# A change to a kernel

A Trainium2 kernel in Tile. Each change is traced through the code before it is run; then its result is given, and at the end why.

## The inputs

From the reference program:

~~~python
D_MODEL = 1024
BATCH = 1
SEQ = 512
DEPTH = 1
HEAD_DIM = 64
N_HEADS_A = 8
N_KV_A = 2
GROUP_A = N_HEADS_A // N_KV_A
N_HEADS_B = 8
WINDOW = 128
WIN_BLOCK = 128
T5_BUCKETS = 32
T5_MAX_DIST = 128
GRID_W = 64
NA_ROWS = 8
NA_COLS = 16
PEER_HEADS = 8
PEER_KEYS = 128
N_EXPERTS = PEER_KEYS * PEER_KEYS
PEER_QDIM = 256
PEER_HALF = PEER_QDIM // 2
PEER_TOPK = 16
PEER_CHUNK = 128
EPS = 1e-6
NEG = -1e30
W_QA = N_HEADS_A * HEAD_DIM
W_KVA = N_KV_A * HEAD_DIM
W_B = N_HEADS_B * HEAD_DIM
D_MIX = W_QA + W_B
D_IN = W_QA + 2 * W_KVA + 3 * W_B
IN_SPLITS = [W_QA, W_QA + W_KVA, W_QA + 2 * W_KVA, W_QA + 2 * W_KVA + W_B, W_QA + 2 * W_KVA + 2 * W_B]
A_Q_HEADS = 8
A_KV_HEADS = 2
A_GROUP = A_Q_HEADS // A_KV_HEADS
B_HEADS = 4
B_V_DIM = 2 * HEAD_DIM
A_Q = A_Q_HEADS * HEAD_DIM
A_KV = A_KV_HEADS * HEAD_DIM
B_QK = B_HEADS * 2 * HEAD_DIM
B_V = B_HEADS * B_V_DIM
MIX_WIDTH = A_Q + B_V
IN_WIDTH = A_Q + 2 * A_KV + 2 * B_QK + B_V
D_FF = 4 * D_MODEL
ROPE_THETA = 10000.0
def setup_inputs(seed=0):
    out = dict(first_inputs(seed))
    for name, value in second_inputs(seed + 1).items():
        if name != "x":
            out[name + "_2"] = value
    return out
def setup_inputs(seed=0):
    import zlib
    import numpy as np
    out = dict(_drawn_inputs(seed))
    spreads = {}
    factors = {'norm1_g': 4.501,
     'sink_a': 8.0,
     'out_norm_a': 4.168,
     'out_norm_b': 4.125,
     'a_q_norm_g_2': 8.0,
     'a_k_norm_g_2': 8.0,
     'b_q_norm_g_2': 5.29,
     'b_k_norm_g_2': 7.051,
     'lambda_q1_2': 5.926,
     'lambda_k1_2': 4.593,
     'lambda_q2_2': 4.564,
     'lambda_k2_2': 8.0}
    for name, (base, spread) in spreads.items():
        noise = np.random.default_rng([zlib.crc32(name.encode()), seed]).standard_normal(out[name].shape)
        drawn = base * np.exp(spread * noise) if base else spread * noise
        out[name] = __import__('jax').numpy.asarray(drawn.astype(out[name].dtype))
    for name, factor in factors.items():
        out[name] = (out[name] * factor).astype(out[name].dtype)
    return out
~~~

## The kernel

This version passes the check below. Parts that the changes do not touch are left out, as marked.

~~~python
from contextlib import ExitStack
import numpy as np
import concourse.bass as bass
import concourse.tile as tile
from concourse import mybir
F32 = mybir.dt.float32
F32R = mybir.dt.float32r
F16 = mybir.dt.float16
U32 = mybir.dt.uint32
I32 = mybir.dt.int32
AF = mybir.ActivationFunctionType
ALU = mybir.AluOpType
AX = mybir.AxisListType
PSUM = bass.MemoryType.PSUM
P = 128
T = 512
D = 1024
KD = 8
EPS = 1e-6
NEG = -1e30
ROWS, COLS = 8, 64
NCH = 128
GRP = 8
NPRE = 44
def _groups():
    pre, fresh = [list(range(*r, 2)) for r in ((0, NPRE), (NPRE, NCH))]
    ngrp, out = NCH // GRP, []
    for g in range(ngrp):
        n = 1 if g == 0 else (len(pre) + ngrp - g - 1) // (ngrp - g)
        pairs = [pre.pop(0) for _ in range(n)]
        pairs += [fresh.pop(0) for _ in range(GRP // 2 - n)]
        out.append([c + j for c in pairs for j in range(2)])
    assert not pre and not fresh
    return out
GROUPS = _groups()
RSQRT_SEED = float(0x5F3759DF)
BOFF = [0, 2, 5, 8, 10]
GSC = 2.0 ** 15
BAND = [(0, 2), (0, 3), (1, 4), (2, 4)]
VEC_COLS = {
    "b_ada": (0, 48), "norm1_g": (48, 8), "norm2_g": (56, 8), "final_g": (64, 8),
    "attn_norm_g_2": (72, 8), "mlp_norm_g_2": (80, 8), "out_norm_a": (88, 4),
    "out_norm_b": (92, 4), "sink_a": (96, 8), "b_subln_g_2": (104, 1),
}
NVEC = 105
def build(tc, a, out, stop=None, tap=None):
    nc = tc.nc
    PE, V, S, G = nc.tensor, nc.vector, nc.scalar, nc.gpsimd
    ld = nc.sync.dma_start
    st = nc.scalar.dma_start
    cnt = [0]
    def nm(s):
        cnt[0] += 1
        return f"{s}_{cnt[0]}"
    def taps(name, ap):
        if tap and name in tap:
            st(tap[name], ap)
    def f(ap):
        return ap.bitcast(F32)
    def bc(ap, axis, shape):
        return ap.unsqueeze(axis).broadcast_to(shape)
    with (
        tc.tile_pool(name="const", bufs=1) as cp,
        tc.tile_pool(name="act", bufs=1) as actp,
        tc.tile_pool(name="w", bufs=1) as wp,
        tc.tile_pool(name="ps", bufs=2, space=PSUM) as pp,
        tc.tile_pool(name="dr", bufs=1, space=bass.MemoryType.DRAM) as dp,
    ):
        phase = [None]
        PSB = {"mm": 2, "S": 3, "T": 2, "O": 1}
        def psum(tag="mm"):
            return pp.tile([P, T], F32, name=nm("p" + tag), tag=tag, bufs=PSB[tag])
        TB = {"sq": 2, "nt": 2, "ot": 2, "g": 2, "acc": 2}
        pools = {}
        def scoped(key, **kw):
            es = ExitStack()
            pools[key] = es.enter_context(tc.tile_pool(name=nm(key), **kw))
            return es
        def big(name="g"):
            tag = name if name in TB else "g"
            return pools["tmp"].tile([P, T], F32, name=nm(name), tag=tag, bufs=TB[tag])
        def small(name, n=4):
            return cp.tile([P, n], F32, name=nm(name), tag=f"sm{n}", bufs=4 if n == 16 else 12)
        def tmp(name, shape=(P, T), dt=F32, bufs=2):
            return phase[0].tile(list(shape), dt, name=nm(name), tag=name, bufs=bufs)
        ident = cp.tile([P, P], F32, name="ident")
        ones = cp.tile([P, P], F32, name="ones")
        vec = cp.tile([P, NVEC], F32, name="vec")
        rowv = cp.tile([P, 8, 64], F32, name="rowv")
        ada = cp.tile([P, 48], F32, name="ada")
        xt = cp.tile([P, KD, T], F32, name="xt")
        ah = actp.tile([P, KD, T], F32R, name="ah")
        al = actp.tile([P, KD, T], F32R, name="al")
        def vcol(name):
            o, n = VEC_COLS[name]
            return vec[:, o:o + n]
        def rawtile():
            return wp.tile([P, 1024], F32, name=nm("wr"), tag="wr", bufs=3)
        def wtile():
            return wp.tile([P, 1024], F32R, name=nm("w"), tag="w", bufs=6)
        def load_split(src, dst=None):
            raw = rawtile()
            hi, lo = dst or (wtile(), wtile())
            ld(raw, src)
            S.copy(hi, raw)
            G.tensor_tensor(lo, raw, f(hi), op=ALU.subtract)
            return hi, lo
        def mm3(ps, wh, wl, xh, xl, first, last):
            PE.matmul(ps, wh, xh, start=first, stop=False)
            PE.matmul(ps, wh, xl, start=False, stop=False)
            PE.matmul(ps, wl, xh, start=False, stop=last)
        firsts = []
        def start(srcs, ws=None):
            ws = ws or [load_split(s) for s in srcs]
            ps, done = [], []
            def go(order=range(KD)):
                if not ps:
                    ps.extend(psum(t) for t in ("mm", "mm", "S", "O")[:len(ws)])
                for k in order:
                    c = slice(k * P, (k + 1) * P)
                    for (hi, lo), p in zip(ws, ps):
                        mm3(p, hi[:, c], lo[:, c], ah[:, k], al[:, k], not done, len(done) == KD - 1)
                    done.append(k)
                if len(done) == KD:
                    firsts.extend(ps)
            return go
        def linear_t(src, tag="mm", queued=True):
            if firsts and queued:
                return firsts.pop(0)
            hi, lo = load_split(src)
            ps = psum(tag)
            for k in range(KD):
                c = slice(k * P, (k + 1) * P)
                mm3(ps, hi[:, c], lo[:, c], ah[:, k], al[:, k], k == 0, k == KD - 1)
            return ps
        def to_rows(ps):
            sb = big("cp")
            S.copy(sb, ps)
            pr = psum("mm")
            for t in range(4):
                PE.transpose(pr[:, t * P:(t + 1) * P], sb[:, t * P:(t + 1) * P], ident)
            return pr
        def rsqrt(y, v, scale, src=None):
            V.tensor_scalar(v, v if src is None else src, scale, EPS, op0=ALU.mult, op1=ALU.add)
            V.tensor_scalar(y.bitcast(I32), v.bitcast(I32), 1, None, op0=ALU.logical_shift_right)
            V.tensor_scalar(y.bitcast(I32), y.bitcast(I32), -1.0, RSQRT_SEED, op0=ALU.mult, op1=ALU.add)
            t = small("nr", max(8, v.shape[1]))[:, :v.shape[1]]
            for _ in range(3):
                V.scalar_tensor_tensor(t, y, -0.5, y, op0=ALU.mult, op1=ALU.mult)
                V.tensor_tensor(t, t, v, op=ALU.mult)
                V.scalar_tensor_tensor(y, t, 1.5, y, op0=ALU.add, op1=ALU.mult)
        class Sums:
            def __init__(self, n, acc=None, tile=None, scale=None):
                self.n, self.i, self.acc = n, 0, acc or (lambda: big("acc"))
                self.tile = tile or (lambda: big("sq"))
                self.scale = scale
            def add(self, x):
                kw = {} if self.scale is None else {"scale": self.scale[:, self.i:self.i + 1]}
                if self.i == 0:
                    self.acc = self.acc()
                sq = self.acc if self.i == 0 else self.tile()
                S.activation(sq, x, AF.Square, **kw)
                self.i += 1
                if self.i == self.n:
                    self.last = sq
                elif self.i > 1:
                    G.tensor_tensor(self.acc, sq, self.acc, op=ALU.add)
            def columns(self):
                parts = [self.acc] if self.n == 1 else [self.acc, self.last]
                ps = psum("T")
                for t in range(4):
                    for j, p in enumerate(parts):
                        PE.matmul(ps[:, t * P:(t + 1) * P], p[:, t * P:(t + 1) * P], ones,
                                  start=j == 0, stop=j == len(parts) - 1)
                return ps.rearrange("p (t n) -> p t n", t=4)[:, :, 0]
        def spread(y):
            dg = big("dg")
            ps = psum("T")
            for t in range(4):
                c = slice(t * P, (t + 1) * P)
                V.tensor_scalar(dg[:, c], ident, y[:, t:t + 1], None, op0=ALU.mult)
                PE.matmul(ps[:, c], ones, dg[:, c], start=True, stop=True)
            return ps
        def rstd_of(sums, dim):
            v, y = small("v"), small("y")
            rsqrt(y, v, 1.0 / dim, sums.columns())
            return spread(y)
        def rstd(tiles, dim):
            sums = Sums(len(tiles))
            for x in tiles:
                sums.add(x)
            return rstd_of(sums, dim)
        def split_to(k, src, bias=None, pool=False):
            if bias is None:
                S.copy(ah[:, k], src)
                (G if pool else V).tensor_tensor(al[:, k], src, f(ah[:, k]), op=ALU.subtract)
            elif pool:
                S.activation(src, src, AF.Identity, bias=bias)
                S.copy(ah[:, k], src)
                G.tensor_tensor(al[:, k], src, f(ah[:, k]), op=ALU.subtract)
            else:
                S.activation(ah[:, k], src, AF.Identity, bias=bias)
                V.scalar_tensor_tensor(al[:, k], src, bias, f(ah[:, k]), op0=ALU.add, op1=ALU.subtract)
        def norm_k(k, gcol, rr, shift=None):
            t = big("nt")
            V.scalar_tensor_tensor(t, xt[:, k], gcol[:, k:k + 1], rr, op0=ALU.mult, op1=ALU.mult)
            split_to(k, t, None if shift is None else shift[:, k:k + 1], k % 2 == 1)
        def norm_to_act(gcol, rr, shift=None):
            for k in range(KD):
                norm_k(k, gcol, rr, shift)
        def unperm(ap):
            return ap.rearrange("p (c r) -> p r c", r=ROWS)
        def plain(ap):
            return ap
        def evac_q(pool, ps_rows, view, scale):
            qs = pool.tile([P, T], F32R, name=nm("qs"), tag="qs", bufs=4)
            src = view(ps_rows)
            o = lambda ap: ap.rearrange("p (r c) -> p r c", r=ROWS) if view is unperm else ap
            S.activation(o(qs[0:64]), src, AF.Copy, scale=scale)
            V.scalar_tensor_tensor(o(qs[64:128]), src, scale, o(f(qs[0:64])), op0=ALU.mult, op1=ALU.subtract)
            return qs
        def evac_k(pool, ps_rows, view, tag="ks", bufs=8):
            k1 = pool.tile([P, T], F32R, name=nm("k1"), tag=tag, bufs=bufs)
            k2 = pool.tile([P, T], F32R, name=nm("k2"), tag=tag, bufs=bufs)
            src = view(ps_rows)
            o = lambda ap: ap.rearrange("p (r c) -> p r c", r=ROWS) if view is unperm else ap
            S.copy(o(k1[0:64]), src)
            V.tensor_tensor(o(k1[64:128]), src, o(f(k1[0:64])), op=ALU.subtract)
            S.copy(k2[64:128], f(k1[0:64]))
            V.tensor_copy(k2[0:64], f(k1[64:128]))
            return k1, k2
        def split_v(vst, ps):
            src = ps.rearrange("p (t h d) -> p t h d", t=4, d=64)
            S.copy(vst[:, :, :, 0], src)
            V.tensor_tensor(vst[:, :, :, 1], src, f(vst[:, :, :, 0]), op=ALU.subtract)
        def diag(col):
            d = phase[0].tile([P, P], F32, name=nm("diag"), tag="diag", bufs=4)
            G.tensor_tensor(d, ident, col.broadcast_to([P, P]), op=ALU.mult)
            return d
        def pv_out(po, dst, perm):
            t = big("ot")[0:64]
            S.copy(t, po[64:128])
            i0, i1 = po[0:64], t
            if perm:
                i0 = i0.rearrange("p (r c) -> p r c", r=ROWS)
                i1 = i1.rearrange("p (r c) -> p r c", r=ROWS)
                dst = unperm(dst)
            V.tensor_tensor(dst, i0, i1, op=ALU.add)
        def residual(src, xsrc, gate=None, acc=None, r=None, each=None):
            for n in range(KD):
                x = big("xr")
                ld(x, xsrc[:, n])
                ps = linear_t(src[n])
                if gate is None:
                    V.scalar_tensor_tensor(x, x, vcol("final_g")[:, n:n + 1], r, op0=ALU.mult, op1=ALU.mult)
                    V.tensor_tensor(xt[:, n], ps, x, op=ALU.add)
                else:
                    ins = V.scalar_tensor_tensor(xt[:, n], ps, gate[:, n:n + 1], x, op0=ALU.mult, op1=ALU.add)
                if acc is not None:
                    acc.add(xt[:, n])
                if each is not None:
                    with tc.issue_after(ins.ins):
                        each(n)
        V.memset(ones, 1.0)
        st(ident, a["ident"])
        st(vec, a["vecs"])
        st(rowv, a["rowv"])
        shift1, scale1, gate1 = ada[:, 0:8], ada[:, 8:16], ada[:, 16:24]
        shift2, scale2, gate2 = ada[:, 24:32], ada[:, 32:40], ada[:, 40:48]
        def ada_unit(jt, raw, silu, pool=False):
            ld(raw, a["w_ada"][jt])
            if pool:
                G.tensor_tensor(raw, raw, silu, op=ALU.mult)
                S.activation(raw, raw, AF.Copy, accum_out=ada[:, jt:jt + 1])
            else:
                V.tensor_tensor_reduce(raw, raw, silu, scale=1.0, scalar=0.0, op0=ALU.mult, op1=ALU.add,
                                       accum_out=ada[:, jt:jt + 1])
        def ada_bias(cols):
            V.tensor_tensor(ada[:, cols], ada[:, cols], vcol("b_ada")[:, cols], op=ALU.add)
        tmp_scope = scoped("tmp", bufs=2)
        with tc.tile_pool(name="b1", bufs=1) as bp:
            phase[0] = bp
            ca = bp.tile([P, D], F32, name="ca")
            ld(ca, a["c"])
            S.activation(ca, ca, AF.Silu)
            cd = dp.tile([P, D], F32, name="cd")
            st(cd, ca)
            pt = [[bp.tile([P, 2, 3, 256], F32R, name=f"pt{i}{j}") for j in "hl"] for i in range(2)]
            vsb = bp.tile([P, 4, 8, 2, 64], F32R, name="vsb")
            def spare(n):
                return bp.tile([P, 10 * P], F32, name=nm("ar"), tag=("s", "bb")[n % 2], bufs=2)[:, :D]
            acc = Sums(KD)
            for k in range(KD):
                if k % 2 == 0:
                    ld(xt[:, k:k + 2], a["x"][:, k:k + 2])
                acc.add(xt[:, k])
            rr = rstd_of(acc, D)
            w1 = a["w_in"]
            wv = vsb.rearrange("p t h s d -> p (t h s d)")
            gm = cp.tile([P, 8], F32, name="gm1")
            ws = []
            for k in range(KD):
                for j in range(2):
                    ada_unit(k + 8 * j, spare(j), ca, j == 0 and k % 2 == 1)
                if k < 4:
                    ws.append(load_split(w1[(4, 5, 0, 1)[k]], (wv[:, :1024], wv[:, 1024:2048]) if k == 3 else None))
                ada_bias(slice(k, k + 9, 8))
                V.scalar_tensor_tensor(gm[:, k:k + 1], scale1[:, k:k + 1], 1.0, vcol("norm1_g")[:, k:k + 1],
                                       op0=ALU.add, op1=ALU.mult)
                norm_k(k, gm, rr, shift1)
            start(None, ws)()
            taps("h1h", f(ah))
            taps("h1l", f(al))
            for pr in pt:
                for p_ in pr:
                    G.memset(f(p_[:, 0, 2, 0:P]), 0.0)
                    G.memset(f(p_[:, 1, 0, P:2 * P]), 0.0)
            o = xt
            place = [(0, 0), (1, 0), (2, 0), (0, 256)]
            def soft(qs, kk, bias, sink):
                mx, den, rd = small("mx"), small("den"), small("rd")
                pss = [psum("S") for _ in range(3)]
                st_ = bp.tile([P, 10 * P], F32, name=nm("s"), tag="s", bufs=2)
                sl = []
                for qt in range(4):
                    k0, k1 = BAND[qt]
                    b_, o_ = place[qt]
                    n = (k1 - k0) * P
                    ps = pss[b_][:, o_:o_ + n]
                    for j in range(2):
                        PE.matmul(ps, qs[:, qt * P:(qt + 1) * P], kk[j][:, k0 * P:k1 * P], start=j == 0, stop=j == 1)
                    s = st_[:, BOFF[qt] * P:BOFF[qt + 1] * P]
                    V.tensor_tensor_reduce(s, ps, bias(qt), scale=1.0, scalar=-3e38,
                                           op0=ALU.add, op1=ALU.max, accum_out=mx[:, qt:qt + 1])
                    sl.append(s)
                if sink is None:
                    V.tensor_scalar(mx, mx, -1.0, None, op0=ALU.mult)
                else:
                    V.tensor_scalar(mx, mx, sink, -1.0, op0=ALU.max, op1=ALU.mult)
                for qt in range(4):
                    S.activation(sl[qt], sl[qt], AF.Exp, bias=mx[:, qt:qt + 1], accum_out=den[:, qt:qt + 1])
                if sink is not None:
                    es = small("es")
                    S.activation(es, mx, AF.Exp, bias=sink)
# ... lines 345 to 378 left out
            vsa = bp.tile([P, 4, 2, 2, 64], F32R, name="vsa")
            split_v(vsa, vtp)
            def proj_a(i):
                qps = linear_t(w1[i])
                qss = [evac_q(bp, qps[64 * j:64 * j + 64], unperm, 0.125) for j in range(2)]
                return [(0, i, j, qss[j], ks[(2 * i + j) // 4]) for j in range(2)]
            def proj_b(i):
                vtp = to_rows(linear_t(w1[14 + i]))
                split_v(vsb[:, :, 2 * i:2 * i + 2], vtp)
                qps = linear_t(w1[6 + i])
                qss = [evac_q(bp, qps[64 * j:64 * j + 64], plain, 0.125) for j in range(2)]
                kps = linear_t(w1[10 + i])
                kss = [evac_k(bp, kps[64 * j:64 * j + 64], plain) for j in range(2)]
                return [(1, i, j, qss[j], kss[j]) for j in range(2)]
            def front(hd):
                kind, i, j, qs, kk = hd
                h = 2 * i + j
                if kind == 0:
                    bt = bp.tile([P, 3 * P], F32, name=nm("ba"), tag="ba", bufs=2)
                    ld(bt, a["bias_a"][h])
                    return soft(qs, kk, lambda qt: bt[:, (BAND[qt][0] - qt + 1) * P:(BAND[qt][1] - qt + 1) * P],
                                vcol("sink_a")[:, h:h + 1])
                bt = bp.tile([P, 10 * P], F32, name=nm("bb"), tag="bb", bufs=2)
                ld(bt, a["bias_b"][h])
                return soft(qs, kk, lambda qt: bt[:, BOFF[qt] * P:BOFF[qt + 1] * P], None)
            def back(hd, sm):
                kind, i, j, _, _ = hd
                h = 2 * i + j
                vst = (lambda kt: vsb[:, kt, h]) if kind else (lambda kt: vsa[:, kt, h // 4])
                mix(sm, vst, pt[h % 2], o[64 * j:64 * j + 64, 4 * kind + i], kind == 0)
                if j == 1:
                    (acc_a, acc_b)[kind].add(o[:, 4 * kind + i])
                if j == 1:
                    ada_unit(16 + i + 4 * kind, rawtile(), ca)
            def out_norm(acc, g0, gn):
                rr = rstd_of(acc, 512)
                for k in range(4):
                    t = big("nt")
                    V.scalar_tensor_tensor(t, o[:, g0 + k], vcol(gn)[:, k:k + 1], rr, op0=ALU.mult, op1=ALU.mult)
                    split_to(g0 + k, t, None, k % 2 == 1)
# ... lines 419 to 444 left out
            def ada_pair(n):
                for j in range(2):
                    ada_unit(24 + 2 * n + j, spare(j), ca)
# ... lines 448 to 453 left out
        gm = cp.tile([P, 8], F32, name="gm2")
# ... lines 455 to 459 left out
        gd = dp.tile([16, P, NCH * 32], F32, name="gd")
        zd = dp.tile([NPRE, P, T], F32, name="zd")
        z_scope = scoped("z", bufs=1)
        def ztile():
            return pools["z"].tile([P, T], F32, name=nm("z"), tag="z", bufs=4)
        def sumtile():
            return pools["x"].tile([P, T], F32, name=nm("s"), tag="s", bufs=3)
        def xtile():
            return pools["x"].tile([P, 1024], F32R, name=nm("wx"), tag="wx", bufs=5)
        tmats = {}
        def fast_scopes():
            t_scope, x_scope = scoped("t", bufs=1), scoped("x", bufs=1)
            for n in "hl":
                tmats[n] = pools["t"].tile([P, 4, 4, 256], F32R, name=nm("t" + n), tag="t" + n)
            return t_scope, x_scope
        def t_operands(k):
            th, tl = tmats["h"], tmats["l"]
            b1, b2 = sumtile(), sumtile()
            t4 = f(xtile()).rearrange("p (i t) -> p i t", i=4)
            V.tensor_tensor(b1, f(ah[:, k]), f(al[:, k]), op=ALU.add)
            V.tensor_tensor(b2, f(ah[:, k + 4]), f(al[:, k + 4]), op=ALU.add)
            V.tensor_tensor(t4[:, 0], b1[:, 256:], b1[:, :256], op=ALU.subtract)
            V.tensor_tensor(t4[:, 1], b2[:, 256:], t4[:, 0], op=ALU.subtract)
            V.tensor_tensor(t4[:, 2], b2[:, 256:], b1[:, 256:], op=ALU.subtract)
            V.tensor_tensor(t4[:, 3], t4[:, 1], b2[:, :256], op=ALU.subtract)
            S.copy(th[:, k], t4)
            V.tensor_tensor(tl[:, k], t4, f(th[:, k]), op=ALU.subtract)
        def fast_pair(src, c, act, out):
            r0, r1 = rawtile(), f(xtile())
            ld(r0, src[c])
            ld(r1, src[c + 1])
            half = lambda t, i: t[:, 512 * i:512 * i + 512].rearrange("p (a b) -> p a b", a=2)
            a11, a12, a21, a22 = half(r0, 0), half(r0, 1), half(r1, 0), half(r1, 1)
            s1, s2, s4, s3 = [sumtile().rearrange("p (a b) -> p a b", a=2) for _ in range(4)]
            bmat = lambda kh, tj: [(t[:, 4 * kh:4 * kh + 4, 256 * tj:256 * tj + 256]) for t in (ah, al)]
            tmat = lambda i: [t[:, :, i - 1] for t in (tmats["h"], tmats["l"])]
            lft, rgt = slice(0, 256), slice(256, 512)
            def product(a, b, ps, w):
                wv = w.rearrange("p (i a b) -> p i a b", i=2, a=2)
                hi, lo = wv[:, 0], wv[:, 1]
                S.copy(hi, a)
                G.tensor_tensor(lo, a, f(hi), op=ALU.subtract)
                for k in range(4):
                    wh, wl = w[:, k * P:(k + 1) * P], w[:, 512 + k * P:512 + (k + 1) * P]
                    PE.matmul(ps, wh, b[0][:, k], start=k == 0, stop=False)
                    PE.matmul(ps, wh, b[1][:, k], start=False, stop=False)
                    PE.matmul(ps, wl, b[0][:, k], start=False, stop=k == 3)
            V.tensor_tensor(s1, a21, a22, op=ALU.add)
            V.tensor_tensor(s2, s1, a11, op=ALU.subtract)
            p16 = psum("T")
            product(a11, bmat(0, 0), p16[:, lft], wtile())
            V.tensor_tensor(s4, a12, s2, op=ALU.subtract)
            V.tensor_tensor(s3, a11, a21, op=ALU.subtract)
            product(s2, tmat(2), p16[:, rgt], xtile())
            q = pools["z"].tile([P, 3, 256], F32, name=nm("q"), tag="q", bufs=2)
            u2 = pools["z"].tile([P, 256], F32, name=nm("u2"), tag="u2", bufs=1)
            S.copy(q[:, 0], p16[:, lft])
            V.tensor_tensor(u2, q[:, 0], p16[:, rgt], op=ALU.add)
            p57 = psum("S")
            product(s1, tmat(1), p57[:, lft], wtile())
            product(s3, tmat(3), p57[:, rgt], xtile())
            V.tensor_tensor(q[:, 1:3], p57.rearrange("p (i t) -> p i t", i=2), bc(u2, 1, [P, 2, 256]), op=ALU.add)
            z1 = ztile()
            V.tensor_tensor(z1[:, rgt], q[:, 2], p57[:, lft], op=ALU.add)
            p23 = psum("S")
            product(a12, bmat(1, 0), p23[:, lft], wtile())
            product(s4, bmat(1, 1), p23[:, rgt], xtile())
            z0 = q[:, 0:2].rearrange("p i t -> p (i t)")
            V.tensor_tensor(z0, z0, p23, op=ALU.add)
            act(z0)
            out(c, z0)
            p4 = psum("T")
            product(a22, tmat(4), p4[:, lft], wtile())
            V.tensor_tensor(z1[:, lft], q[:, 2], p4[:, lft], op=ALU.subtract)
            act(z1)
            out(c + 1, z1)
        def plain_z(c, tag="mm"):
            z = ztile()
            S.activation(z, linear_t(a["u"][c], tag, False), AF.Gelu_apprx_tanh)
            return z
        def pre():
            for c in range(NPRE):
                st(zd[c], plain_z(c))
                yield
        pre = pre()
        with tc.tile_pool(name="tk", bufs=1) as kp:
            ee = [kp.tile([P, 4, 8, 16], F32, name=f"ee{i}") for i in range(3)]
            iot = kp.tile([P, P, 2], F16, name="iot")
# ... lines 548 to 550 left out
            io16 = kp.tile([P, 8, 2], F16, name="io16")
            V.tensor_copy(io16, iot[:, 0:16, 0].rearrange("p (a j) -> p a j", j=2))
            SH = (P, 2, 4, 16)
            HK = (P, 8, 16)
            def flat(ap):
                return ap.rearrange("p h t k -> p (h t) k")
# ... lines 557 to 618 left out
            with tc.tile_pool(name="qy", bufs=1) as yp:
                phase[0] = yp
                vv = yp.tile([P, 2, 8, 4, 16], F32, name="vv")
                ii = yp.tile([P, 2, 8, 4, 16], U32, name="ii")
                def sub_keys():
                    skh, skl = [], []
                    for g in range(2):
                        raw = rawtile()
                        hi = yp.tile([P, 8, P], F32R, name=f"skh{g}")
                        lo = yp.tile([P, 8, P], F32R, name=f"skl{g}")
# ... lines 629 to 636 left out
                for hh in range(16):
# ... lines 638 to 641 left out
                    ytile = lambda n, shape=(P, T), dt=F32, bufs=2: yp.tile(list(shape), dt, name=nm(n), tag=n, bufs=bufs)
                    qh, ql = ytile("qh", dt=F32R), ytile("ql", dt=F32R)
                    S.copy(qh, ps)
                    V.tensor_tensor(ql, ps, f(qh), op=ALU.subtract)
                    ps2 = psum("T")
                    mm3(ps2, skh[hh // 8][:, hh % 8], skl[hh // 8][:, hh % 8], qh, ql, True, True)
                    sT = ytile("sT", bufs=1)
                    S.copy(sT, ps2)
                    ps3 = psum("T")
                    for t in range(4):
                        PE.transpose(ps3[:, t * P:(t + 1) * P], sT[:, t * P:(t + 1) * P], ident)
                    sc = ytile("sc", (P, 4, P))
                    S.copy(sc.rearrange("p t n -> p (t n)"), ps3)
                    for t in range(4):
                        s2 = ytile("sc2", (P, P), bufs=1)
                        v8, i8 = vv[:, half, h, t], ii[:, half, h, t]
                        V.max(v8[:, 0:8], sc[:, t])
                        V.max_index(i8[:, 0:8], v8[:, 0:8], sc[:, t])
                        V.match_replace(s2, v8[:, 0:8], sc[:, t], -3e38)
                        V.max(v8[:, 8:16], s2)
                        V.max_index(i8[:, 8:16], v8[:, 8:16], s2)
                    next(pend, None)
                    if hh % 2 == 0:
# ... lines 665 to 671 left out
            with tc.tile_pool(name="gg", bufs=2) as gp:
                phase[0] = gp
                silu = gp.tile([P, D], F32, name="silu", bufs=1)
                ld(silu, cd)
                for tt in range(4):
                    pst = psum("T")
                    for j in range(3):
                        PE.transpose(pst[:, j * P:(j + 1) * P], ee[j][:, tt].rearrange("p h k -> p (h k)"), ident)
                    e1t, e2t, gh, gl = (tmp(n, (P, P), dt=F16, bufs=1 if n == "gl" else 2) for n in ("e1t", "e2t", "gh", "gl"))
                    S.copy(e1t, pst[:, 0:P])
                    S.copy(e2t, pst[:, P:2 * P])
                    S.activation(gh, pst[:, 2 * P:3 * P], AF.Copy, scale=GSC)
                    V.scalar_tensor_tensor(gl, pst[:, 2 * P:3 * P], GSC, gh, op0=ALU.mult, op1=ALU.subtract)
                    for sub in range(4):
                        gev = gp.tile([P, P, 32], F32, name=nm("gev"), tag="gev")
                        for q in range(2):
                            t0 = sub * 32 + q * 16
                            sh = [P, 8, P, 2]
                            lt, rh, rl = (gp.tile(sh, F16, name=nm(n), tag=n) for n in ("lt", "rh", "rl"))
                            i4 = bc(iot, 1, sh)
                            pr = lambda ap: bc(ap[:, t0:t0 + 16].rearrange("p (a j) -> p a j", j=2), 2, sh)
                            V.tensor_tensor(lt, i4, pr(e1t), op=ALU.is_equal)
                            V.tensor_tensor(rl, i4, pr(e2t), op=ALU.is_equal)
# ... lines 695 to 697 left out
                            for w in range(4):
                                pg = psum("S")
                                for j in range(4):
                                    tk = 4 * w + j
                                    oo = pg[:, j * P:(j + 1) * P]
                                    lw = lt[:, tk // 2, :, tk % 2]
                                    PE.matmul(oo, lw, rh[:, tk // 2, :, tk % 2], start=True, stop=False)
                                    PE.matmul(oo, lw, rl[:, tk // 2, :, tk % 2], start=False, stop=True)
                                c0 = q * 16 + 4 * w
                                S.activation(gev[:, :, c0:c0 + 4], pg.rearrange("p (t e) -> p e t", t=4),
                                             AF.Copy, scale=1.0 / GSC)
                        if sub % 2:
                            ada_unit(40 + 2 * tt + sub // 2, gp.tile([P, D], F32, name=nm("ar"), tag="ar"), silu)
                        st(gd[4 * tt + sub], gev.rearrange("p e t -> p (e t)"))
                ada_bias(slice(40, 48))
                for _ in pre:
                    pass
        if stop == "tk":
            with tc.tile_pool(name="dbg", bufs=2) as bp:
                for b in range(16):
                    g = bp.tile([P, NCH * 32], F32, name=nm("g"), tag="g")
                    ld(g, gd[b])
                    st(tap["gd"][b], g)
            return
        def down(ats, src, gate, done=None):
            na = len(ats)
            half = 3 * na // 4
            def run(ps, w, cs):
                for c in cs:
                    q = slice(c * P, (c + 1) * P)
                    mm3(ps, w[0][:, q], w[1][:, q], *ats[c], c == 0, c == na - 1)
            for n in range(KD):
                if n == 0:
                    ws = [load_split(src[n]) for n in range(2)]
                    pss = [psum(), psum()]
                    for cs in (range(half), range(half, na)):
                        for ps, w in zip(pss, ws):
                            run(ps, w, cs)
                if n < 2:
                    ps = pss[n]
                else:
                    w, ps = load_split(src[n]), psum()
                    run(ps, w, range(na))
                if gate is None:
                    V.tensor_tensor(xt[:, n], ps, xt[:, n], op=ALU.add)
                else:
                    V.scalar_tensor_tensor(xt[:, n], ps, gate[:, n:n + 1], xt[:, n], op0=ALU.mult, op1=ALU.add)
                if done is not None:
                    done(n)
        xd = dp.tile([P, KD, T], F32, name="xd")
        def final_sums(n):
            st(xd[:, n], xt[:, n])
            acc1.add(xt[:, n])
            acc2.add(xt[:, n])
        t_scope, x_scope = fast_scopes()
        acc1, acc2 = [Sums(KD, sumtile, ztile, s) for s in (None, vcol("final_g"))]
        with tc.tile_pool(name="pe", bufs=1) as ep:
            phase[0] = ep
            def gate_pair(c):
                gt = ep.tile([P, 16, 2, 32], F32, name=nm("gt"), tag="gt", bufs=2)
                ld(gt.rearrange("p b e t -> p b (e t)"), gd[:, :, c * 32:(c + 2) * 32].rearrange("b p w -> p b w"))
                return gt
            def gated(z, gt, j):
                r3 = lambda ap: ap.rearrange("p (b t) -> p b t", t=32)
                V.tensor_tensor(r3(z), r3(z), gt[:, :, j], op=ALU.mult)
                xh, xl = [ep.tile([P, T], F32R, name=nm("a" + s), tag="a" + s, bufs=GRP + 1) for s in "hl"]
                S.copy(xh, z)
                V.tensor_tensor(xl, z, f(xh), op=ALU.subtract)
                return xh, xl
            def early(n):
                if 1 <= n <= 4:
                    t_operands(n - 1)
            for gi, chunks in enumerate(GROUPS):
                ats = {}
                pairs = chunks[::2]
                for c in pairs[:1] + pairs[-2:-1] + pairs[1:-2] + pairs[-1:]:
                    gt = gate_pair(c)
                    def use(cc, z, gt=gt):
                        ats[cc] = gated(z, gt, cc % 2)
                    if c < NPRE:
                        for j in range(2):
                            z = ztile()
                            ld(z, zd[c + j])
                            use(c + j, z)
                    elif gi == 0:
                        for j in range(2):
                            use(c + j, plain_z(c + j, "S"))
                    else:
                        fast_pair(a["u"], c, lambda z: S.activation(z, z, AF.Gelu_apprx_tanh), use)
                after = early if gi == 0 else final_sums if gi == len(GROUPS) - 1 else None
                down([ats[c] for c in chunks], a["v"][gi], gate2, after)
        taps("x1p", xt)
        taps("ada", ada)
        if stop == "peer":
            return
        c1, c2 = acc1.columns(), acc2.columns()
        x_scope.close()
        t_scope.close()
        z_scope.close()
        tmp_scope = scoped("tmp", bufs=2)
        v1, v2, y1, y2 = small("v"), small("v"), small("y"), small("y")
        rsqrt(y1, v1, 1.0 / D, c1)
        V.tensor_tensor(v2, c2, y1, op=ALU.mult)
        V.tensor_tensor(v2, v2, y1, op=ALU.mult)
        rsqrt(y2, v2, 1.0 / D)
        y12 = small("y")
        V.tensor_tensor(y12, y1, y2, op=ALU.mult)
        r12 = spread(y12)
        g12 = cp.tile([P, 8], F32, name="g12")
        V.tensor_tensor(g12, vcol("final_g"), vcol("attn_norm_g_2"), op=ALU.mult)
        w2 = a["w_in_2"]
        go = start([w2[4], w2[5], w2[0]])
        norm_to_act(g12, r12)
        go()
        r1s = big("acc")
        S.copy(r1s, spread(y1))
        with tc.tile_pool(name="b2", bufs=1) as bp:
            phase[0] = bp
            o = xt
            lam = small("lam")
            gk = bp.tile([P, 64], F32, name="gk")
            V.tensor_tensor(gk, rowv[:, 2], rowv[:, 3], op=ALU.mult)
            sg = bp.tile([P, 1], F32, name="sg")
            V.tensor_scalar(sg, vcol("b_subln_g_2"), 1.0 - (0.8 - 0.6), None, op0=ALU.mult)
            PTB = 3
            VB0 = 2
            def pt_tiles():
                return [bp.tile([P, 4, 256], F32R, name=nm("pt" + s), tag="pt" + s, bufs=PTB) for s in "hl"]
            def stile():
                return bp.tile([P, T], F32, name=nm("s"), tag="s", bufs=6)
            def row_sums(ps, ss):
                row = qp.tile([P, T], F32, name=nm("row"), tag="row", bufs=3)
                S.copy(row, ps)
                sq = big("sq")
                S.activation(sq, ps, AF.Square)
                V.tensor_reduce(ss, sq.rearrange("p (g d) -> p g d", d=64), axis=AX.X, op=ALU.add)
                return row
            def normed(row, rs, tab=None, gmul=None):
                d3 = row.rearrange("p (g d) -> p g d", d=64)
                V.tensor_tensor(d3, d3, bc(rs, 2, [P, 8, 64]), op=ALU.mult)
                r4 = row.rearrange("p (t h d) -> p t h d", t=4, d=64)
                if gmul is not None:
                    V.tensor_tensor(d3, d3, bc(gmul, 1, [P, 8, 64]), op=ALU.mult)
                if tab is not None:
                    gc, gs = tab
                    rot = big("rot")
                    o4 = rot.rearrange("p (t h d) -> p t h d", t=4, d=64)
                    for b_ in range(2):
                        for s_ in range(2):
                            co, ci = 32 * b_ + 16 * s_, 32 * b_ + 16 * (1 - s_)
                            V.tensor_tensor(o4[:, :, :, co:co + 16], r4[:, :, :, ci:ci + 16],
                                            bc(gs[:, :, b_, s_], 2, [P, 4, 2, 16]), op=ALU.mult)
                    V.tensor_tensor(r4, r4, bc(gc, 2, [P, 4, 2, 64]), op=ALU.mult)
                    G.tensor_tensor(row, row, rot, op=ALU.add)
            def to_cols(row):
                pc = psum("T")
                for t in range(4):
                    PE.transpose(pc[:, t * P:(t + 1) * P], row[:, t * P:(t + 1) * P], ident)
                return pc
            def put_t(pst, pts, qt):
                hi = pts[0][:, :, (qt % 2) * P:(qt % 2 + 1) * P]
                lo = pts[1][:, :, (qt % 2) * P:(qt % 2 + 1) * P]
                src = pst.rearrange("p (j q) -> p j q", q=P)
                S.copy(hi, src)
                V.tensor_tensor(lo, src, f(hi), op=ALU.subtract)
            with tc.tile_pool(name="qk2", bufs=1) as qp:
                rope = big("rope").rearrange("p (a t d) -> p a t d", a=2, t=4)
                st(rope, a["rope"])
                tabs = []
                for gi in range(2):
                    gc = qp.tile([P, 4, 64], F32, name=f"gc{gi}")
                    gs = qp.tile([P, 4, 2, 2, 16], F32, name=f"gs{gi}")
                    V.tensor_tensor(gc, rope[:, 0], bc(rowv[:, gi], 1, [P, 4, 64]), op=ALU.mult)
                    g5 = rowv[:, gi].rearrange("p (b s w) -> p b s w", b=2, s=2)
                    r5 = rope[:, 1].rearrange("p t (b s w) -> p t b s w", b=2, s=2)
                    for s_ in range(2):
                        V.tensor_tensor(gs[:, :, :, s_], r5[:, :, :, s_], bc(g5[:, :, 1 - s_], 1, [P, 4, 2, 16]), op=ALU.mult)
                    tabs.append((gc, gs))
                lj = qp.tile([P, 2, 64], F32, name="lj")
                V.tensor_tensor(lj, rowv[:, 4:8:2], rowv[:, 5:8:2], op=ALU.mult)
                V.tensor_reduce(lam[:, 0:2], lj, axis=AX.X, op=ALU.add)
                S.activation(lam[:, 0:2], lam[:, 0:2], AF.Exp)
                V.tensor_tensor(lam[:, 2:3], lam[:, 0:1], lam[:, 1:2], op=ALU.subtract)
                V.tensor_scalar(lam[:, 2:3], lam[:, 2:3], 0.8 - 0.6, -1.0, op0=ALU.add, op1=ALU.mult)
                def one_row(src, tab):
                    ss, rs = small("ss", 8), small("rs", 8)
                    row = row_sums(to_rows(linear_t(src)), ss)
                    rsqrt(rs, ss, 1.0 / 64)
                    normed(row, rs, tab)
                    return row
                krow = one_row(w2[4], tabs[1])
                vsa = qp.tile([P, 4, 2, 2, 64], F32R, name="vsa2")
                split_v(vsa, to_rows(linear_t(w2[5])))
                vbh = qp.tile([P, 4, T], F32R, name="vbh")
                vbl = qp.tile([P, 4, T], F32R, name="vbl")
                ksa = []
                def pa(i):
                    qrow = one_row(w2[i], tabs[0])
                    yield
                    if i == 0:
                        kcp = to_cols(krow)
                        ksa.extend(evac_k(qp, kcp[64 * j:64 * j + 64], plain, "ksa", 4) for j in range(2))
                    qcp = to_cols(qrow)
                    yield [(0, 2 * i + j, evac_q(qp, qcp[64 * j:64 * j + 64], plain, 0.125), ksa[i // 2])
                           for j in range(2)]
                def vb(h):
                    vp = to_rows(linear_t(w2[14 + h])).rearrange("p (t d) -> p t d", t=4)
                    c = slice(h * P, (h + 1) * P)
                    S.copy(vbh[:, :, c], vp)
                    V.tensor_tensor(vbl[:, :, c], vp, f(vbh[:, :, c]), op=ALU.subtract)
# ... lines 908 to 922 left out
                def half_front(hd, hf):
                    kind, h, qs, kk = hd
                    res = []
                    for qt in (2 * hf, 2 * hf + 1):
# ... lines 927 to 938 left out
                        else:
                            bt = qp.tile([P, T], F32, name=nm("bd"), tag="bd", bufs=2)
# ... lines 941 to 977 left out
                def finish(hd, po):
                    kind, h, _, _ = hd
                    if kind == 0:
                        pv_out(po, o[64 * (h % 2):64 * (h % 2) + 64, h // 2], False)
                    else:
                        ov = big("ot")
                        S.copy(ov, po)
                        rr = rstd([ov], P)
                        V.scalar_tensor_tensor(o[:, 4 + h], ov, sg[:, 0:1], rr, op0=ALU.mult, op1=ALU.mult)
# ... lines 987 to 994 left out
                def do_back(hd, hf, res):
                    if hf == 0:
                        pos[id(hd)] = psum("O")
                    po = pos[id(hd)]
                    half_back(hd, hf, res, po)
                    if hf == 1:
                        finish(hd, po)
# ... lines 1002 to 1035 left out
        def relu2(z):
            V.scalar_tensor_tensor(z, z, 0.0, z, op0=ALU.max, op1=ALU.mult)
        with tc.tile_pool(name="ml", bufs=1) as ep:
            def hidden(c, z):
                xh, xl = [ep.tile([P, T], F32R, name=nm("u" + s), tag="u" + s, bufs=GRP + 1) for s in "hl"]
                S.copy(xh, z)
                V.tensor_tensor(xl, z, f(xh), op=ALU.subtract)
                ats.append((xh, xl))
# ... lines 1044 to 1068 left out
    def unit_t(w):
        k, n = w.shape
        return c(w.reshape(k // P, P, n // P, P).transpose(2, 1, 0, 3).reshape(n // P, P, k))
# ... lines 1072 to 1098 left out
    def bucket(rel):
        n = np.abs(rel)
        large = 8 + sum((n >= th).astype(np.int64) for th in (12, 16, 23, 32, 46, 64, 91))
        return np.where(rel > 0, 16, 0) + np.where(n < 8, n, large)
# ... lines 1103 to 1129 left out
def kernel(**inputs):
# ... lines 1131 to 1134 left out
    aps = {k: nc.dram_tensor(f"in_{k}_dram", v.shape, mybir.dt.from_np(v.dtype), kind="ExternalInput").ap()
           for k, v in arrays.items()}
    out = nc.dram_tensor("out_0_dram", (P, KD, T), F32, kind="ExternalOutput").ap()
# ... lines 1138 to 1146 left out
~~~

## The check

Each version is built for the chip and then run in the instruction-level simulator with its race detector on. The run must end, and the outputs must be finite and agree with the reference within bounds. A version can fail by a data race, a semaphore race, a deadlock, NaN or inf, wrong values, a read of memory that it has not written, or a refusal by the build. The simulator fills memory that was never written with NaN and refuses most reads of bytes that still belong to an earlier tile. Tile gives a tile its slot at its first write; tiles of one tag take their slots in the order in which the code first writes them, while other ready work may be reordered; a deadlock over slots is found when the kernel is built.

## Change 1, to the kernel above

~~~diff
--- before.py
+++ after.py
@@ -86,7 +86,6 @@
         ident = cp.tile([P, P], F32, name="ident")
         ones = cp.tile([P, P], F32, name="ones")
         vec = cp.tile([P, NVEC], F32, name="vec")
-        rowv = cp.tile([P, 8, 64], F32, name="rowv")
         ada = cp.tile([P, 48], F32, name="ada")
         xt = cp.tile([P, KD, T], F32, name="xt")
         ah = actp.tile([P, KD, T], F32R, name="ah")
@@ -264,7 +263,6 @@
         V.memset(ones, 1.0)
         st(ident, a["ident"])
         st(vec, a["vecs"])
-        st(rowv, a["rowv"])
         shift1, scale1, gate1 = ada[:, 0:8], ada[:, 8:16], ada[:, 16:24]
         shift2, scale2, gate2 = ada[:, 24:32], ada[:, 32:40], ada[:, 40:48]
         def ada_unit(jt, raw, silu, pool=False):
@@ -719,6 +717,82 @@
                     ld(g, gd[b])
                     st(tap["gd"][b], g)
             return
+        vmats = []
+        def v_operands(m, b11, b21):
+            th, tl = vmats[m]
+            b1, b2 = ztile(), ztile()
+            t4 = f(xtile()).rearrange("p (i t) -> p i t", i=4)
+            G.tensor_tensor(b1, f(b11[0]), f(b11[1]), op=ALU.add)
+            G.tensor_tensor(b2, f(b21[0]), f(b21[1]), op=ALU.add)
+            V.tensor_tensor(t4[:, 0], b1[:, 256:], b1[:, :256], op=ALU.subtract)
+            V.tensor_tensor(t4[:, 1], b2[:, 256:], t4[:, 0], op=ALU.subtract)
+            V.tensor_tensor(t4[:, 2], b2[:, 256:], b1[:, 256:], op=ALU.subtract)
+            V.tensor_tensor(t4[:, 3], b2[:, :256], t4[:, 1], op=ALU.subtract)
+            S.copy(th, t4)
+            V.tensor_tensor(tl, t4, f(th), op=ALU.subtract)
+        def fast_down(n, ats, src, gate):
+            nf, na = len(vmats), len(ats)
+            r0, r1, h0, l0, h1, l1 = rawtile(), rawtile(), wtile(), wtile(), wtile(), wtile()
+            for r, h, l, m in ((r0, h0, l0, n), (r1, h1, l1, n + 1)):
+                ld(r, src[m])
+                S.copy(h, r)
+                G.tensor_tensor(l, r, f(h), op=ALU.subtract)
+            part = lambda t, s_: t.rearrange("p (m s d) -> p m s d", s=2, d=P)[:, :nf, s_]
+            a11, a12, a21, a22 = part(r0, 0), part(r0, 1), part(r1, 0), part(r1, 1)
+            sums = []
+            for _ in range(2):
+                sm_, w = sumtile(), xtile()
+                sums.append((sm_.rearrange("p (i m d) -> p i m d", i=2, d=P), sm_, w))
+            (s12, _, _), (s34, _, _) = sums
+            s1, s2, s3, s4 = s12[:, 0], s12[:, 1], s34[:, 0], s34[:, 1]
+            V.tensor_tensor(s1, a21, a22, op=ALU.add)
+            V.tensor_tensor(s2, s1, a11, op=ALU.subtract)
+            V.tensor_tensor(s3, a11, a21, op=ALU.subtract)
+            V.tensor_tensor(s4, a12, s2, op=ALU.subtract)
+            for _, sm_, w in sums:
+                S.copy(w[:, :T], sm_)
+                G.tensor_tensor(w[:, T:], sm_, f(w[:, :T]), op=ALU.subtract)
+            raw = lambda hl, i: [t[:, i * P:(i + 1) * P] for t in hl]
+            swt = lambda w, i, m: [w[:, T * j + (i * nf + m) * P:][:, :P] for j in range(2)]
+            lft, rgt = slice(0, 256), slice(256, 512)
+            act = lambda i, c: [t[:, c] for t in ats[i]]
+            tmat = lambda i, m: [t[:, i - 1] for t in vmats[m]]
+            def product(ps, w, x, plain=None, half=None):
+                rest = range(2 * nf, na) if plain else ()
+                for i in rest:
+                    mm3(ps, *raw(plain, i), *act(i, half), i == 2 * nf, w is None and i == na - 1)
+                for m in range(nf if w else 0):
+                    mm3(ps, *w(m), *x(m), not rest and m == 0, m == nf - 1)
+            p16 = psum("T")
+            product(p16[:, lft], lambda m: raw((h0, l0), 2 * m), lambda m: act(2 * m, lft))
+            product(p16[:, rgt], lambda m: swt(sums[0][2], 1, m), lambda m: tmat(2, m))
+            q = pools["z"].tile([P, 3, 256], F32, name=nm("q"), tag="q", bufs=2)
+            u2 = pools["z"].tile([P, 256], F32, name=nm("u2"), tag="u2", bufs=1)
+            S.copy(q[:, 0], p16[:, lft])
+            V.tensor_tensor(u2, q[:, 0], p16[:, rgt], op=ALU.add)
+            p57 = psum("S")
+            product(p57[:, lft], lambda m: swt(sums[0][2], 0, m), lambda m: tmat(1, m))
+            product(p57[:, rgt], lambda m: swt(sums[1][2], 0, m), lambda m: tmat(3, m))
+            V.tensor_tensor(q[:, 1:3], p57.rearrange("p (i t) -> p i t", i=2), bc(u2, 1, [P, 2, 256]), op=ALU.add)
+            p23 = psum("S")
+            product(p23[:, lft], lambda m: raw((h0, l0), 2 * m + 1), lambda m: act(2 * m + 1, lft), (h0, l0), lft)
+            product(p23[:, rgt], lambda m: swt(sums[1][2], 1, m), lambda m: act(2 * m + 1, rgt), (h0, l0), rgt)
+            z0 = q[:, 0:2].rearrange("p i t -> p (i t)")
+            V.tensor_tensor(z0, z0, p23, op=ALU.add)
+            p4 = psum("T")
+            product(p4[:, lft], lambda m: raw((h1, l1), 2 * m + 1), lambda m: tmat(4, m), (h1, l1), lft)
+            product(p4[:, rgt], None, None, (h1, l1), rgt)
+            z1 = ztile()
+            V.tensor_tensor(z1.rearrange("p (i t) -> p i t", i=2), p4.rearrange("p (i t) -> p i t", i=2),
+                            bc(q[:, 2], 1, [P, 2, 256]), op=ALU.add)
+            V.tensor_tensor(z1[:, rgt], z1[:, rgt], p57[:, lft], op=ALU.add)
+            for i, z in ((n, z0), (n + 1, z1)):
+                add_out(i, z, gate)
+        def add_out(n, ps, gate):
+            if gate is None:
+                V.tensor_tensor(xt[:, n], ps, xt[:, n], op=ALU.add)
+            else:
+                V.scalar_tensor_tensor(xt[:, n], ps, gate[:, n:n + 1], xt[:, n], op0=ALU.mult, op1=ALU.add)
         def down(ats, src, gate, done=None):
             na = len(ats)
             half = 3 * na // 4
@@ -729,19 +803,22 @@
             for n in range(KD):
                 if n == 0:
                     ws = [load_split(src[n]) for n in range(2)]
+                    for m in range(len(vmats)):
+                        v_operands(m, ats[2 * m], ats[2 * m + 1])
                     pss = [psum(), psum()]
                     for cs in (range(half), range(half, na)):
                         for ps, w in zip(pss, ws):
                             run(ps, w, cs)
-                if n < 2:
-                    ps = pss[n]
+                if n >= 2 and vmats:
+                    if n % 2 == 0:
+                        fast_down(n, ats, src, gate)
                 else:
-                    w, ps = load_split(src[n]), psum()
-                    run(ps, w, range(na))
-                if gate is None:
-                    V.tensor_tensor(xt[:, n], ps, xt[:, n], op=ALU.add)
-                else:
-                    V.scalar_tensor_tensor(xt[:, n], ps, gate[:, n:n + 1], xt[:, n], op0=ALU.mult, op1=ALU.add)
+                    if n < 2:
+                        ps = pss[n]
+                    else:
+                        w, ps = load_split(src[n]), psum()
+                        run(ps, w, range(na))
+                    add_out(n, ps, gate)
                 if done is not None:
                     done(n)
         xd = dp.tile([P, KD, T], F32, name="xd")
@@ -750,7 +827,7 @@
             acc1.add(xt[:, n])
             acc2.add(xt[:, n])
         t_scope, x_scope = fast_scopes()
-        acc1, acc2 = [Sums(KD, sumtile, ztile, s) for s in (None, vcol("final_g"))]
+        acc1, acc2 = [Sums(KD, lambda: f(xtile())[:, :T], ztile, s) for s in (None, vcol("final_g"))]
         with tc.tile_pool(name="pe", bufs=1) as ep:
             phase[0] = ep
             def gate_pair(c):
@@ -760,14 +837,17 @@
             def gated(z, gt, j):
                 r3 = lambda ap: ap.rearrange("p (b t) -> p b t", t=32)
                 V.tensor_tensor(r3(z), r3(z), gt[:, :, j], op=ALU.mult)
-                xh, xl = [ep.tile([P, T], F32R, name=nm("a" + s), tag="a" + s, bufs=GRP + 1) for s in "hl"]
+                xh, xl = [ep.tile([P, T], F32R, name=nm("a" + s), tag="a" + s, bufs=GRP) for s in "hl"]
                 S.copy(xh, z)
                 V.tensor_tensor(xl, z, f(xh), op=ALU.subtract)
                 return xh, xl
             def early(n):
                 if 1 <= n <= 4:
                     t_operands(n - 1)
+            tv = ep.tile([P, 2, 4, 256], F32R, name="tv")
             for gi, chunks in enumerate(GROUPS):
+                if gi == 1:
+                    vmats.extend([(ah[:, 0:4, 256:], al[:, 0:4, 256:]), (tv[:, 0], tv[:, 1])])
                 ats = {}
                 pairs = chunks[::2]
                 for c in pairs[:1] + pairs[-2:-1] + pairs[1:-2] + pairs[-1:]:
@@ -786,6 +866,7 @@
                         fast_pair(a["u"], c, lambda z: S.activation(z, z, AF.Gelu_apprx_tanh), use)
                 after = early if gi == 0 else final_sums if gi == len(GROUPS) - 1 else None
                 down([ats[c] for c in chunks], a["v"][gi], gate2, after)
+        vmats.clear()
         taps("x1p", xt)
         taps("ada", ada)
         if stop == "peer":
@@ -814,6 +895,8 @@
         with tc.tile_pool(name="b2", bufs=1) as bp:
             phase[0] = bp
             o = xt
+            rowv = bp.tile([P, 8, 64], F32, name="rowv")
+            ld(rowv, a["rowv"])
             lam = small("lam")
             gk = bp.tile([P, 64], F32, name="gk")
             V.tensor_tensor(gk, rowv[:, 2], rowv[:, 3], op=ALU.mult)
~~~

### Trace

1. Inventory, in diff order.
 - `rowv` leaves `cp`, together with its `st` load.
 - `v_operands` is new. It uses 2 `z`, 1 `wx` and `vmats[m]`.
 - `fast_down` is new. It uses `wr` x2, `w` x4, `s` x2, `wx` x2, `q`, `u2`, PSUM `T`, `S`, `S`, `T`, and one `z`.
 - `add_out` is new, and `down` is rerouted for n >= 2.
 - The `acc1`/`acc2` accumulators move from tag `s` to tag `wx`.
 - Tags `ah`/`al` in `ep` go from 9 to 8 buffers, and `tv` [P,2,4,256] is new.
 - `vmats` is filled at gi 1 and cleared after the loop.
 - `rowv` is allocated in `b2` and loaded with `ld`.

2. `rowv`: is there a read before the new write? The printed reads are `rowv[:, 2]`, `rowv[:, 3]`, `rowv[:, gi]`, `rowv[:, 4:8:2]` and `rowv[:, 5:8:2]`, all inside `b2` after `ld(rowv, a["rowv"])`. Indices 0 to 7 are all second-block norms and lambdas. The partly omitted first-block bodies show no use. The RAW dependency on the load is tracked, so the name is written first.

3. Does `ah[:, 0:4, 256:]` still hold something needed when group 1 overwrites it? In `fast_pair` the reads are `bmat(0, 0)` (k 0..3, columns 0..255), `bmat(1, 0)` and `bmat(1, 1)` (k 4..7). `bmat(0, 1)` is never called. `t_operands(0..3)` reads the full rows, but it is traced in group 0 by `early`. `plain_z` reads all of `ah`, but only in `pre` (exhausted by `for _ in pre`) and at gi 0. After the loop `norm_to_act` rewrites all of `ah` before `go()`. The region is dead, and WAR edges hold the overwrite behind the earlier matmuls.

4. Shapes of `vmats`. `th` is `ah[:, 0:4, 256:]` or `tv[:, 0]`, both [P,4,256], and `t4` is [P,4,256]. `tmat(i, m)` gives `t[:, i-1]`, [P,256] with unit step. Each group rewrites all four rows for m=0 and m=1 before `fast_down(2)`. The group-0 path has `range(len(vmats))` empty and never reads `tv`.

5. Algebra. With nf=2 and na=8, `part` views 1024 as (m=4, s=2, d=128) and keeps m 0,1, so A11 is block 2m of src[n], A12 is block 2m+1, and A21, A22 are the same blocks of src[n+1]. B11/B12 are the halves of `ats[2m]`, B21/B22 those of `ats[2m+1]`.
 - T1=B12-B11, T2=B22-T1, T3=B22-B12, and row 3 is B21-T2.
 - `p16` = A11·B11 | S2·T2, so u2=P1+P6.
 - `p57` = S1·T1 | S3·T3, so q1=u2+P5 and q2=u2+P7.
 - `p23` = A12·B21 | S4·B22, so z0 is [P1+P2, u2+P5+P3], which is C11, C12.
 - z1 left = q2 + A22(B21-T2) = C21, and z1 right = q2+P5 = C22.
 The sign of row 3 is flipped from `t_operands`, and the combine adds where `fast_pair` subtracts. The two agree.

6. Remaining chunks 4..7: `rest = range(4, 8)`. `p23` halves add h0 blocks times `act(i, half)`, and `p4` halves add h1 blocks. Each output half gets them exactly once: C11, C12 through `p23`, C21, C22 through `p4`. The shared U terms contain none of them, so nothing is counted twice.

7. Flags. With `plain`, start is at i=4. For m=0 the expression `not rest and m == 0` is False, and stop is at m=1. For `w is None`, stop is at i=7. Without `plain`, `rest` is `()` and start is at m=0. Could the right half's start clear the left half's bits mid-group? The Trainium skill's PSUM page warns that two groups open at once in the same bank × quadrant lose partial sums if both use `first_mm`. Here each left group is traced to its stop before the right one starts, and PE matmuls complete in program order. An interleaving would require the scheduler to reorder writes to the same PSUM tile; the printed code leaves that to the tracked WAW dependencies and gives no sign of it.

8. `swt(w, i, m)` starts at 512j+(2i+m)128, with maximum 896, ending at 1024. That matches the s12 layout (i, m, d), with the hi copy in `w[:, :T]` and the lo one in `w[:, T:]`. In bounds and fully written.

9. Operand legality. GpSimd ops touch only SBUF tiles. `V.tensor_tensor(z1, p4, bc(q[:, 2]))` and the add of `p57[:, lft]` each have one PSUM input. All operands begin at partition 0. Moving N=256 and both matmul operands are F32R.

10. Slots: can a tag be fully held by tiles with later uses? `ah`/`al`, 8 buffers: a group makes 8 pairs, all last read in its own `down`, before the next `gated`. `wr`: 2 of 3. `w`: 4 of 6, with earlier ones released by prior matmuls. `s`: 2 of 3, with no accumulator there now. `wx` in the last group: `acc1` and `acc2` hold 2 from `final_sums(0)`, `v_operands` ran before that, and `fast_down` needs 2 more, so 4 of 5. `z`: one z1, transient squares, then two `last` tiles at n=7. First-write order follows code order in each tag.

11. PSUM: `mm` holds 2 for n 0,1, then `T` x2 and `S` x2 of 3 per `fast_down`. `p57` stays live to the z1 add beside `p23`, leaving one `S`. No excess.

12. Order of `done`: `fast_down(2)` updates xt[2] and xt[3], then `done(2)` and `done(3)` read them. Likewise 4/5 and 6/7. `acc` as `f(xtile())[:, :T]` is [P,512] F32, and `columns()` reads it before `x_scope.close()`.

13. Space in the `pe` phase, bytes per partition.
 - const: 512+512+448+192+16384 = 18048, plus smalls padded to 32 B (384+384+256+96 = 1120) = 19168.
 - `act` 32768; `w` 12288+24576 = 36864.
 - z 8192+6144+1024 = 15360; x 6144+20480 = 26624; t 32768.
 - pe: gt 8192, a 32768, tv 8192 = 49152.
 Total 212704. The limit of 224 KiB less 16 KiB and small reserves is about 212,800, so about 100 bytes remain. Omitted lines might add a small const tile, but that margin absorbs a few. In `b2` the moved `rowv` is neutral.

14. Later `down` calls: `vmats.clear()` makes `n >= 2 and vmats` false, so the old path with `add_out(n, ps, None)` runs.

15. Accuracy: operands are recombined as hi+lo in fp32, then split again. For n >= 2, half of K in each group after group 0 goes through one Winograd level, the scheme `fast_pair` already applies upstream. Growth is a small factor.

16. Weighing: no certain fault was found. The riskiest new access is the overwrite of `ah[:, 0:4, 256:]`, closed by `bmat(0, 0)` being the only use of k 0..3 in `fast_pair`. Residual risks are the margin of about 100 bytes (build refusal) and rounding. The forecast is a pass.

Verdict before the run: it passes the check (chance of passing: 83 in 100).

### Result

The version passed the check.

## Why change 1 passed

A near version deadlocked:

~~~text
DeadlockException: Deadlock detected!
Tile wr_3474_19702 (needed by I-19710, InstDMACopy from kernel.py::737) is waiting for a slot of tag 'wr' of pool 'w' (bufs=3); all of that tag's slots are held by wr_3452_19582, wr_3453_19583, wr_3473_19701.
Tile s_3460_19596 (needed by I-19600, InstTensorTensor from kernel.py::750) is waiting for a slot of tag 's' of pool 'x_1303' (bufs=3); all of that tag's slots are held by s_3448_19570, s_3449_19572, s_3458_19594.
If the tiles on a line above must be live at the same time, raise bufs= for their tag or give some of them another tag.
  line 1221, in kernel: with tile.TileContext(nc) as tc:
~~~

From that version to this one (the hunks that bear on the fault; 3 others are left out):

~~~diff
--- before.py
+++ after.py
@@ -828,5 +828,5 @@
             acc2.add(xt[:, n])
         t_scope, x_scope = fast_scopes()
-        acc1, acc2 = [Sums(KD, sumtile, ztile, s) for s in (None, vcol("final_g"))]
+        acc1, acc2 = [Sums(KD, lambda: f(xtile())[:, :T], ztile, s) for s in (None, vcol("final_g"))]
         with tc.tile_pool(name="pe", bufs=1) as ep:
             phase[0] = ep
~~~

The weakest spot is tag `s` of pool `x`, with `bufs=3`. In the last group `final_sums` runs after each output chunk, and `acc1` and `acc2` stay live until `acc1.columns()` and `acc2.columns()`, after the loop. `fast_down` then takes two `sumtile()` tiles, and both must be live: `s4` is computed from `s2`, which sits in the first, and is written into the second. With `sumtile` as the accumulator factory that makes 2 + 2 = 4 tiles for 3 slots.

The near version's message shows it. Slots are held by `s_3448_19570`, `s_3449_19572` and `s_3458_19594`, while `s_3460_19596` waits. Counting `nm` calls makes the first two likely the accumulators and the last two the sums of `fast_down(2)`. The `wr` line is likely a consequence: `wr_3452` and `wr_3453` fit `r0` and `r1` of that stalled call, `wr_3473` and `wr_3474` those of the next.

The line that prevents it is `Sums(KD, lambda: f(xtile())[:, :T], ztile, s)`. Tag `wx` then holds 2 accumulators plus 2 split sums, 4 of 5, and `s` holds 2 of 3. The rule, that a tile waits for a free slot of its tag, comes from the message. The old kernel used `sumtile` accumulators safely because its last `down` took no `s` tile.

The trace in hindsight. On step 7: the two halves are disjoint columns of one PSUM tile, and Tile gives two TensorE accesses to one bank queue order only. Step 10 decided it: it counts `s` at 2 of 3 "with no accumulator there now" and `wx` at 4 of 5 in the last group. That is the cause the near version exposes.

Step 13 recounts to 212704 against about 212,800 bytes. The old `rowv` (2048) and the ninth `ah`/`al` pair (4096) help pay for `tv` (8192); keeping `rowv` in `cp` alone would give 214752, over the limit (not run).

The pass settles the space, slot and rounding doubts for this check. The order of the two halves' matmuls in step 7 thus rests on queue order; the simulator met no fault there, which settles nothing about a chip. Steps 2, 13 and 14 rest partly on left-out lines.

To carry over. When a helper that takes several tiles of one tag is called between updates of long-lived accumulators, count the accumulators and the helper's simultaneous tiles together against that tag's `bufs`, in the last group as well as a middle one.
